# A change to a kernel

A Trainium2 kernel in raw Bass. Each change is traced through the code before it is run; then its result is given, and at the end why.

## The inputs

From the reference program:

~~~python
D_MODEL = 1024
BATCH = 1
SEQ = 512
DEPTH = 1
GRID_W = 64
CTX_LEN = 256
D_A = D_MODEL
HEAD_A = 64
H_A = D_A // HEAD_A
R_W = 64
R_A = 64
R_G = 128
SHIFT_W = 3
GN_EPS = 64e-5
D_B = D_MODEL
CHUNK = 128
G_B = 8
C_B = D_B // G_B
N_EXP = 16
CAP_FACTOR = 2
D_FF = 2 * D_MODEL
N_RWKV = 3 * D_A + 2 * R_W + 2 * R_A + R_G
N_IN = N_RWKV + 2 * D_B + 2 * D_MODEL
ALPHA = (2 * DEPTH) ** 0.25
BETA = (8 * DEPTH) ** -0.25
LN_EPS = 1e-5
_first_inputs = first_inputs
_narrow_inputs = first_inputs
DEPTH_2 = 2
N_EVEN = (DEPTH_2 + 1) // 2
N_ODD = DEPTH_2 // 2
EPS = 1e-6
DA_HEADS = 4
DA_HEAD_DIM = 64
DA_WIDTH = DA_HEADS * 2 * DA_HEAD_DIM
Q_BLOCK = 128
T5_BUCKETS = 32
T5_MAX_DIST = 128
LRU_WIDTH = D_MODEL // 2
LRU_BLOCKS = 8
LRU_BLOCK = LRU_WIDTH // LRU_BLOCKS
CONV_W = 4
CONV_PAD = (2, 1)
LRU_C = 8.0
EVEN_IN = 4 * DA_WIDTH + 2 * LRU_WIDTH
EVEN_MIX = DA_WIDTH + LRU_WIDTH
NA_HEADS = 16
NA_HEAD_DIM = 64
NA_WIDTH = NA_HEADS * NA_HEAD_DIM
NA_WIN_R = 8
NA_WIN_C = 16
def setup_inputs(seed=0):
    out = dict(first_inputs(seed))
    for name, value in second_inputs(seed + 1).items():
        if name != "x":
            out[name + "_2"] = value
    return out
def setup_inputs(seed=0):
    import zlib
    import numpy as np
    out = dict(_drawn_inputs(seed))
    spreads = {}
    factors = {'ada_b_2': 6.959,
     'norm_g_2': 8.0,
     'final_g_2': 8.519,
     't5_table_2': 8.0,
     'da_lam_2': 8.0,
     'da_subln_g_2': 8.0,
     'lru_conv_b_2': 8.0,
     'lru_w_a_2': 3.358,
     'lru_b_a_2': 47.69,
     'lru_b_x_2': 8.0,
     'na_rpb_2': 8.0}
    for name, (base, spread) in spreads.items():
        noise = np.random.default_rng([zlib.crc32(name.encode()), seed]).standard_normal(out[name].shape)
        drawn = base * np.exp(spread * noise) if base else spread * noise
        out[name] = __import__('jax').numpy.asarray(drawn.astype(out[name].dtype))
    for name, factor in factors.items():
        out[name] = (out[name] * factor).astype(out[name].dtype)
    return out
~~~

## The kernel

This version passes the check below. Parts that the changes do not touch are left out, as marked.

~~~python
from contextlib import ExitStack
import concourse.bass as bass
import numpy as np
from concourse import mybir
F32 = mybir.dt.float32
ALU = mybir.AluOpType
ACT = mybir.ActivationFunctionType
AX = mybir.AxisListType
P = 128
T, TC, D = 512, 256, 1024
TA = T + TC
KT = D // P
NX, NC_ = T // P, TC // P
NT = NX + NC_
HEAD = 64
# ... lines 16 to 19 left out
N_EXP, CAP, D_FF = 16, 64, 2048
class Steps:
    def __init__(self, eng, sem, base=0):
        self.eng, self.sem, self.base, self.n = eng, sem, base, 0
    def then(self, ins):
        self.n += 1
        return ins.then_inc(self.sem, 1)
    def settle(self):
        self.eng.wait_ge(self.sem, self.base + self.n)
    def last(self, ins):
        self.then(ins)
        self.settle()
class Core:
    def __init__(self, nc, A, stack):
        self.nc, self.A, self.stack = nc, A, stack
        self.bank = [stack.enter_context(nc.psum_tensor(f"bank{i}", [P, 512], F32)) for i in range(8)]
        self.ident = self.sb("ident", [P, P])
# ... lines 37 to 42 stand in the diff
        self.mod = self.sb("mod", [P, 96, 3])
    def hold(self, eng, name):
        eng.sem_inc(self.held[name], 1)
    def sb(self, name, shape, stack=None):
        return (stack or self.stack).enter_context(self.nc.sbuf_tensor(name, shape, F32))
    def sem(self, name):
        return self.nc.alloc_semaphore(name)
def stage_constants(k):
    nc, A = k.nc, k.A
    zeroed, loaded, turned, copied = (k.sem("const_" + x) for x in "zeroed loaded turned copied".split())
    with ExitStack() as s, nc.Block() as block:
# ... lines 54 to 80 left out
        def _(pe):
            pe.wait_ge(k.ident_made, 3)
            pe.wait_ge(loaded, 16 * len(loads))
            pe.transpose(k.bank[0][:, 0:112], rows1[:], k.ident[0:112, 0:112]).then_inc(turned, 1)
            pe.transpose(k.bank[1][:, 0:70], rows2[:], k.ident[0:70, 0:70]).then_inc(turned, 1)
        @block.vector
        def _(dve):
# ... lines 88 to 90 left out
                b = slice(HEAD * h, HEAD * h + HEAD)
                own.then(dve.memset(k.head_ones[b, b], 1.0))
            dve.wait_ge(turned, 1)
# ... lines 94 to 116 stand in the diff
        sd = k.sb("sd", [P, NT], s)
# ... lines 118 to 124 stand in the diff
                for i, c in enumerate((A["c"][0], A["c_ctx"], A["c_2"][0])):
# ... lines 126 to 157 stand in the diff
                act.activation(hT[:, j, T:TA], k.bank[2 + 2 * (j % 2)][:, 0:TC], ACT.Identity,
                               scale=sc[:, j, 1:2], bias=k.mod[:, j, 1:2]).then_inc(S["moved_c"], 1)
        @block.vector
        def _(dve):
            own = Steps(dve, own_d)
            dve.memset(eps[:], LN_EPS).then_inc(S["stats"], 1)
            dve.wait_ge(S["x_in"], 32)
            for t in range(NT):
                for h in range(2):
                    own.then(dve.bn_stats(st[:, t, h, :], xt[:, t, h * 512:(h + 1) * 512]))
            own.settle()
            for t in range(NT):
                dve.bn_aggr(mv[:, t, :], st[:, t, :, :]).then_inc(S["stats"], 1)
            dve.wait_ge(S["std"], 1)
            own.last(dve.reciprocal(rs[:], sd[:]))
# ... lines 173 to 183 stand in the diff
                dve.wait_ge(S["turned"], 2 * j + 1)
                dve.tensor_scalar(hT[:, j, 0:T], k.bank[1 + 2 * (j % 2)][:], sc[:, j, 0:1], k.mod[:, j, 0:1],
                                  ALU.mult, ALU.add).then_inc(S["moved_x"], 1)
        @block.tensor
# ... lines 188 to 211 stand in the diff
                    pe.wait_ge(S["moved_x"], j - 1)
                    pe.wait_ge(S["moved_c"], j - 1)
                for t in range(NT):
                    b = 1 + 2 * (j % 2) + (t >= NX)
                    o = (t if t < NX else t - NX) * P
                    last = pe.transpose(k.bank[b][:, o:o + P], xt[:, t, j * P:(j + 1) * P], k.ident[:])
                    if t in (NX - 1, NT - 1):
                        last.then_inc(S["turned"], 1)
def shifted(own, dve, parts, w):
# ... lines 221 to 225 left out
    own.settle()
    for dst, z, n in parts:
        own.then(dve.scalar_tensor_tensor(dst[:, 0:n - 1], z[:, 1:n], w[2], dst[:, 0:n - 1], ALU.mult, ALU.add))
    own.settle()
def stage_low_rank(k, hT, th, da, sg):
    nc, A = k.nc, k.A
    loaded, mm, shift_done = (k.sem("lr_" + x) for x in "loaded mm shift_done".split())
    PER = 6
# ... lines 234 to 242 stand in the diff
            for f in range(3):
                for b, lo, n in ((2 * f, 0, T), (2 * f + 1, T, TC)):
                    for j in range(KT):
# ... lines 246 to 251 stand in the diff
            for f in range(3):
# ... lines 253 to 258 stand in the diff
            for d in range(2):
                act.activation(th[:, d, :], z[HEAD * d:HEAD * d + HEAD, 0, :], ACT.Tanh)
            act.wait_ge(shift_done, 2 * PER)
            for d in range(2):
# ... lines 263 to 268 stand in the diff
LEVELS = 5
def scan_masks(k, s):
    nc = k.nc
    m = dict(
# ... lines 273 to 277 left out
    made = k.sem("mask_made")
# ... lines 279 to 317 left out
def stage_scan(k, hT, th, da, sg, ya, spare):
    nc, A = k.nc, k.A
    bank = k.bank
# ... lines 321 to 324 left out
    S = {n: k.sem("scan_" + n) for n in names}
    own_d, own_p = k.sem("scan_dve"), k.sem("scan_pool")
    OWN_D, OWN_P = 23, 13
    with ExitStack() as s:
# ... lines 329 to 338 left out
        eps = k.sb("gn_eps", [P, 1], s)
# ... lines 340 to 348 left out
        eb = k.sb("eb", [P, 2, TA], s)
        e3 = k.sb("e3", [P, T], s)
# ... lines 351 to 363 stand in the diff
        V, B, K = 0, 6, 18
        w_rkv = A["w_in"][0, :, 0:3 * D].rearrange("(i p) (s n c) -> p i s n c", p=P, s=3, n=KT)
        taps = A["shift_conv"][0, :, 0:3 * D].rearrange("w (s n c) -> n w s c", s=3, n=KT)
# ... lines 367 to 370 left out
        w2 = A["w2"][0].rearrange("d r (n c) -> n r d c", c=P)
# ... lines 372 to 384 left out
        def _(sp):
            def load(dst, src, sem):
                sp.dma_start(dst, src).then_inc(S[sem], 16)
# ... lines 388 to 420 left out
        def _(pe):
# ... lines 422 to 497 left out
            half = [slice(0, HEAD), slice(HEAD, P)]
# ... lines 499 to 670 left out
        def _(act):
# ... lines 672 to 703 left out
            with act.Fori(0, KT) as j:
# ... lines 705 to 716 left out
                for g in range(0, 8, 2):
                    act.wait_ge(S["tok_turned"], j * 8 + g + 1)
                    n = min(4, 30 - 4 * g)
                    f(tok[:, 4 * g:4 * g + n, :], bank[(4 + g) % 8][:, 0:n * P].rearrange("p (i c) -> p i c", c=P), ACT.Copy)\
                        .then_inc(S["tok_act"], 1)
                def x0(n):
                    act.wait_ge(S["x0_turned"], j * 6 + n + 1)
# ... lines 724 to 730 stand in the diff
                for n in range(0, STEPS, 2):
                    x0(n)
# ... lines 733 to 926 left out
def stage_merge(k, hT, ya, x1):
    nc, A = k.nc, k.A
    bank = k.bank
    RING = 3
    U0, V0, G0 = N_RWKV, N_RWKV + D, N_RWKV + 2 * D
    w_in = lambda c: A["w_in"][0, :, c:c + 512]
    chunks = [w_in(V0), w_in(V0 + 512), w_in(U0), w_in(U0 + 512)] + [w_in(G0 + 512 * i) for i in range(4)]
# ... lines 934 to 941 left out
    at = {o[:2]: i for i, o in enumerate(outs)}
# ... lines 943 to 945 left out
    S = {n: k.sem("mg_" + n) for n in names}
    w_loaded = [k.sem(f"mg_w{i}") for i in range(RING)]
    own_d = k.sem("mg_dve")
    with ExitStack() as s, nc.Block() as block:
        ring = [k.sb(f"mg_ring{i}", [P, KT, 512], s) for i in range(RING)]
# ... lines 951 to 954 left out
        sb_row = k.sb("sb_row", [1, 8, P], s)
        gain = k.sb("gain", [P, 2, D], s)
        row = k.sb("gt1_row", [P, D], s)
        diag = k.sb("mg_diag", [P, KT, P], s)
        eps = k.sb("mg_eps", [P, 1], s)
        st = k.sb("mg_st", [P, NX, 2, 6], s)
        mv = k.sb("mg_mv", [P, NX, 2], s)
        rs = k.sb("mg_rs", [P, NX], s)
        v = x1
        sw = gates[:, 0:2, :].rearrange("p a (g q) -> p (a g) q", q=P)
# ... lines 965 to 975 stand in the diff
            sp.wait_ge(S["v_normed"], NX)
            sp.dma_start(gain[:, 0, :], A["ln1_g"][0].partition_broadcast(P)).then_inc(S["ln1_in"], 16)
            sp.dma_start(gain[:, 1, :], A["ln1_b"][0].partition_broadcast(P)).then_inc(S["ln1_in"], 16)
            sp.wait_ge(S["moved_dve"], nth[at["b", 7]])
            sp.dma_start(xt, A["x"][0].rearrange("(n p) d -> p n d", p=P)).then_inc(S["x_in"], 16)
# ... lines 981 to 994 stand in the diff
                if c is not None and (i == 0 or outs[i - 1][2] != c):
                    pe.wait_ge(w_loaded[c % RING], 16 * (c // RING + 1))
                w = ring[c % RING] if c is not None else None
                f = slice(n % 4 * P, n % 4 * P + P)
                if kind == "v":
                    for j in range(KT):
                        last = mm(o, hT[:, j, f], w[:, j, :], start=(j == 0), stop=(j == KT - 1))
                elif kind in ("u", "gate"):
                    for j in range(KT):
                        last = mm(o, w[:, j, f], hT[:, j, 0:T], start=(j == 0), stop=(j == KT - 1))
                elif kind == "mix":
                    if n == 0:
                        pe.wait_ge(S["w_moved"], 2)
# ... lines 1008 to 1033 left out
                    pe.sem_inc(S["used"], 1)
# ... lines 1035 to 1055 left out
        def _(dve):
# ... lines 1057 to 1060 left out
                dve.tensor_copy(swT[:, 4 * i:4 * i + 4, :], bank[7][:].rearrange("p (g q) -> p g q", g=4)).then_inc(S["w_moved"], 1)
# ... lines 1062 to 1083 left out
            for i, (kind, n, _) in enumerate(outs):
# ... lines 1085 to 1089 left out
                        dve.tensor_copy(row[:, 512 * h:512 * h + 512], bank[7][:]).then_inc(S["row_moved"], 1)
# ... lines 1091 to 1103 left out
                else:
                    t, c = n % NX, slice(n // NX * 512, n // NX * 512 + 512)
                    dve.tensor_tensor(x1[:, t, c], o, row[:, c], ALU.mult).then_inc(S["moved_dve"], 1)
                    dve.wait_ge(S["moved_dve"], nth[i])
                    own.then(dve.scalar_tensor_tensor(x1[:, t, c], xt[:, t, c], ALPHA, x1[:, t, c], ALU.mult, ALU.add))
            own.settle()
            dve.wait_ge(S["ln1_in"], 32)
            norm(x1, 1, S["res"])
def norm_rows(dve, own, x, st, mv, rs, stats, std, n_std, center=True):
# ... lines 1113 to 1115 left out
    own.settle()
    for t in range(NX):
# ... lines 1118 to 1124 stand in the diff
    own_d, own_p = k.sem("rt_dve"), k.sem("rt_pool")
    affinity = nc.dram_tensor("affinity_dram", [N_EXP, T], F32).ap()
    with ExitStack() as s, nc.Block() as block:
        w = k.sb("router_w", [P, KT, N_EXP], s)
        hT = k.sb("h2T", [P, KT, T], s)
        st = k.sb("rt_st", [P, NX, 2, 6], s)
        mv = k.sb("rt_mv", [P, NX, 2], s)
        rs = k.sb("rt_rs", [P, NX], s)
        eps = k.sb("rt_eps", [P, 1], s)
        top = k.sb("rt_top", [P, NX], s)
        total = k.sb("rt_total", [P, NX], s)
        affT = k.sb("affT", [N_EXP, T], s)
        rows = k.sb("aff_rows", [P, N_EXP, T], s)
# ... lines 1138 to 1150 stand in the diff
            own.last(pool.memset(lt[:], 1.0))
            pool.affine_select(out=lt[:], in_=lt[:], compare_op=ALU.is_ge, fill=0.0, base=-1,
                               pattern=[[-1, P]], channel_multiplier=1).then_inc(S["lt_made"], 1)
        @block.scalar
        def _(act):
            act.wait_ge(S["stats"], NX + 1)
            act.activation(rs[:], mv[:, :, 1], ACT.Sqrt, bias=eps[:, 0:1]).then_inc(S["std"], 1)
            for j in range(0, KT, 2):
                act.wait_ge(S["turned"], j + 1)
                act.activation(hT[:, j, :], bank[j % 4][:], ACT.Identity, scale=sc2[:, j:j + 1],
                               bias=k.mod[:, 3 * KT + j, 0:1]).then_inc(S["moved"], 1)
# ... lines 1162 to 1167 stand in the diff
                if j >= 4:
                    pe.wait_ge(S["moved" if j % 2 == 0 else "normed"], (j // 2 - 1) if j % 2 == 0 else NX + j // 2 - 1)
                for t in range(NX):
                    if j == 0:
                        pe.wait_ge(S["normed"], t + 1)
                    last = pe.transpose(bank[j % 4][:, t * P:t * P + P], xn[:, t, j * P:j * P + P], k.ident[:])
                last.then_inc(S["turned"], 1)
            pe.wait_ge(S["w_in"], 16)
            pe.wait_ge(S["moved"], KT // 2)
            pe.wait_ge(S["normed"], NX + KT // 2)
            for n in range(NX):
                for j in range(KT):
                    last = pe.matmul(bank[4][:, n * N_EXP:n * N_EXP + N_EXP], hT[:, j, n * P:n * P + P], w[:, j, :],
                                     start=(j == 0), stop=(j == KT - 1))
            last.then_inc(S["logits"], 1)
            pe.wait_ge(S["aff_done"], 1)
# ... lines 1184 to 1189 stand in the diff
            dve.memset(eps[:], LN_EPS).then_inc(S["stats"], 1)
            own.last(dve.tensor_scalar(sc2[:], k.mod[:, 4 * KT:5 * KT, 0], 1.0, None, ALU.add))
            norm_rows(dve, own, x1, st, mv, rs, S["stats"], S["std"], 1)
            for t in range(NX):
                dve.tensor_scalar(xn[:, t, :], x1[:, t, :], mv[:, t, 0:1], rs[:, t:t + 1],
                                  ALU.subtract, ALU.mult).then_inc(S["normed"], 1)
            for j in range(1, KT, 2):
                dve.wait_ge(S["turned"], j + 1)
                dve.tensor_scalar(hT[:, j, :], bank[j % 4][:], sc2[:, j:j + 1], k.mod[:, 3 * KT + j, 0:1],
                                  ALU.mult, ALU.add).then_inc(S["normed"], 1)
# ... lines 1200 to 1209 left out
            dve.tensor_copy(affT[:], bank[5][0:N_EXP, :]).then_inc(S["a_moved"], 1)
# ... lines 1211 to 1214 left out
            for n in range(NX):
                for e in range(N_EXP):
                    a = aff[:, n, e:e + 1]
                    if n:
                        own.then(dve.tensor_scalar(cmp[:, 0, 0:n * P], rows[:, e, 0:n * P], a, 0.0, ALU.is_ge, ALU.add,
                                                   part[:, 0, n, e:e + 1]))
                    own.then(dve.tensor_scalar(cmp[:, 0, n * P:T], rows[:, e, n * P:T], a, 0.0, ALU.is_gt, ALU.add,
                                               part[:, 1, n, e:e + 1]))
                    own.then(dve.scalar_tensor_tensor(cmp[:, 1, n * P:n * P + P], rows[:, e, n * P:n * P + P], a, lt[:],
                                                      ALU.is_equal, ALU.mult, part[:, 2, n, e:e + 1]))
# ... lines 1225 to 1248 stand in the diff
        gplaceT = k.sb("gplaceT", [P, T], s)
        xe = k.sb("xe", [P, KT, P], s)
        sil = k.sb("sil", [P, 2, 512], s)
        hid = k.sb("hid", [P, 2, 512], s)
        hidT = k.sb("hidT", [P, D_FF // P, P], s)
        y = k.sb("ex_y", [P, D], s)
# ... lines 1255 to 1257 left out
        row = k.sb("gt2_row", [P, D], s)
        st = k.sb("ex_st", [P, NX, 2, 6], s)
        mv = k.sb("ex_mv", [P, NX, 2], s)
        rs = k.sb("ex_rs", [P, NX], s)
        eps = k.sb("ex_eps", [P, 1], s)
        gain = ring[0][:, 0:2 * D].rearrange("p (a d) -> p a d", a=2)
# ... lines 1264 to 1276 stand in the diff
        def _(pool):
            pool.iota(iota_i[:], pattern=[[1, CAP]], base=0, channel_multiplier=0).then_inc(S["iota_made"], 1)
            pool.memset(acc[:], 0.0).then_inc(S["iota_made"], 1)
        @block.tensor
# ... lines 1281 to 1287 stand in the diff
                    pe.wait_ge(S["diag_made"], 8)
                for j in range(4):
                    last = mm(bank[7][:, j * P:j * P + P], k.ones[:], diag[:, j, :], start=True, stop=True)
                last.then_inc(S["row_mm"], 1)
            pe.wait_ge(S["row_moved"], 2)
            def both(q, i, out, lhs, cols, width, first, last):
                r = None
# ... lines 1295 to 1305 stand in the diff
                    pe.wait_ge(S["gx_moved"], q * 2 + 2)
                else:
                    pe.wait_ge(S["hidT_made"], q * NF + f)
                for i in range(4):
                    r = pe.transpose(bank[4][:, i * P:i * P + P], hid[:, f % 2, i * P:i * P + P], k.ident[:])
                r.then_inc(S["hid_turned"], 1)
            with pe.Fori(0, PAIRS) as q:
# ... lines 1313 to 1317 left out
                pe.wait_ge(S["added"], q * 8)
# ... lines 1319 to 1349 left out
                for n in range(NX):
                    for h in range(2):
                        o = 2 * n + h
                        if o >= 2:
                            pe.wait_ge(S["added"], q * 8 + o - 1)
# ... lines 1355 to 1357 left out
        def _(act):
            with act.Fori(0, PAIRS) as q:
                for half in range(2):
                    act.wait_ge(S["gathered"], q * 2 + half + 1)
                    for j in range(4):
                        t = 4 * half + j
                        r = act.activation(xe[:, t, :], turn_bank(half)[:, j * P:j * P + P], ACT.Identity,
# ... lines 1365 to 1371 stand in the diff
                        act.wait_ge(S["hid_turned"], q * NF + f)
                        act.activation(hidT[:, 4 * f - 4:4 * f, :].rearrange("p a c -> p (a c)"), bank[4][:],
                                       ACT.Copy).then_inc(S["hidT_made"], 1)
# ... lines 1375 to 1381 stand in the diff
            act.activation(rs[:], mv[:, :, 1], ACT.Sqrt, bias=eps[:, 0:1]).then_inc(S["std"], 1)
        @block.vector
        def _(dve):
            own = Steps(dve, own_d)
            for h in range(2):
                if h:
                    dve.wait_ge(S["row_mm"], 1)
                for j in range(4):
                    dve.tensor_scalar(diag[:, j, :], k.ident[:], k.mod[:, 5 * KT + 4 * h + j, 0:1], None,
                                      ALU.mult).then_inc(S["diag_made"], 1)
                dve.wait_ge(S["row_mm"], h + 1)
                dve.tensor_copy(row[:, 512 * h:512 * h + 512], bank[7][:]).then_inc(S["row_moved"], 1)
# ... lines 1394 to 1398 left out
            with dve.Fori(0, PAIRS) as q:
                dve.wait_ge(S["gathered"], q * 2)
                dve.wait_ge(S["turned_p"], q)
                pick = lambda m: m[:, :, bass.ds(q * 2, 2)].unsqueeze(3).to_broadcast(every)
                dve.tensor_tensor(place[:], iota[:].unsqueeze(1).unsqueeze(1).to_broadcast(every), pick(rank),
                                  ALU.is_equal).then_inc(S["places_made"], 1)
                dve.wait_ge(S["places_made"], q * 2 + 1)
                dve.tensor_tensor(gplace[:], place[:], pick(aff), ALU.mult).then_inc(S["places_made"], 1)
                dve.wait_ge(S["turned_p"], q + 1)
# ... lines 1408 to 1414 stand in the diff
                    else:
                        dve.wait_ge(S["hid_turned"], q * NF)
                    dve.tensor_tensor(hid[:, f % 2, :], sil[:, f % 2, :], bank[2 + f % 2][:], ALU.mult).then_inc(S["hid_made"], 1)
                dve.wait_ge(S["added"], q * 8)
                for o in range(8):
                    n, c = o // 2, slice(512 * (o % 2), 512 * (o % 2) + 512)
                    dve.wait_ge(S["scattered"], q * 8 + o + 1)
                    dve.tensor_tensor(acc[:, n, c], acc[:, n, c], turn_bank(o % 2)[:], ALU.add).then_inc(S["added"], 1)
            dve.wait_ge(S["added"], 8 * PAIRS)
# ... lines 1424 to 1440 left out
DA_HEADS, LRU_C, LAM_INIT = 4, 8.0, 0.8 - 0.6
# ... lines 1442 to 1447 left out
def stage_rms_mod(k, x, hT, layer):
    nc, bank = k.nc, k.bank
    base = 48 + 24 * layer
    S = {n: k.sem(f"rms{layer}_" + n) for n in "eps_made square std normed turned moved_d moved_a gain_made".split()}
    own_d = k.sem(f"rms{layer}_dve")
    with ExitStack() as s, nc.Block() as block:
        xn = k.sb(f"rms{layer}_xn", [P, NX, D], s)
        ss = k.sb(f"rms{layer}_ss", [P, NX], s)
        eps = k.sb(f"rms{layer}_eps", [P, 1], s)
        gain = k.sb(f"rms{layer}_gain", [P, KT], s)
        @block.scalar
        def _(act):
# ... lines 1460 to 1465 left out
            for j in range(0, KT, 2):
                act.wait_ge(S["turned"], j + 1)
                act.activation(hT[:, j, :], bank[j % 4][:], ACT.Identity, scale=gain[:, j:j + 1],
                               bias=k.mod[:, base + j, 2:3]).then_inc(S["moved_a"], 1)
# ... lines 1470 to 1489 left out
                dve.tensor_scalar(xn[:, n, :], x[:, n, :], ss[:, n:n + 1], None, ALU.mult).then_inc(S["normed"], 1)
# ... lines 1491 to 1494 left out
def stage_project_out(k, mixT, x, w_out, layer):
    nc, bank = k.nc, k.bank
    base = 48 + 24 * layer + 2 * KT
    S = {n: k.sem(f"po{layer}_" + n) for n in "w0_in w1_in diag_made row_mm row_moved made gated".split()}
    own_d = k.sem(f"po{layer}_dve")
    with ExitStack() as s, nc.Block() as block:
        w = k.sb(f"po{layer}_w", [P, 2, KT, 512], s)
        diag = k.sb(f"po{layer}_diag", [P, KT, P], s)
        row = k.sb(f"po{layer}_row", [P, 2, 512], s)
# ... lines 1504 to 1531 left out
                dve.tensor_copy(row[:, h, :], bank[6 + h][:]).then_inc(S["row_moved"], 1)
# ... lines 1533 to 1540 left out
def stage_even_mixer(k, hT, mixT):
    nc, A, bank = k.nc, k.A, k.bank
# ... lines 1543 to 1545 left out
    S = {n: k.sem("ev_" + n) for n in names}
# ... lines 1547 to 1549 left out
    W = T + 2 + 1
    bias_rows = nc.dram_tensor("t5_rows_dram", [DA_HEADS, 2 * T], F32)
    w_in = A["even_w_in_2"][0].rearrange("(i p) (s n c) -> n s p i c", p=P, s=6, n=4)
    starts = t5_starts()
    with ExitStack() as s, nc.Block() as block:
        tab = k.sb("t5_tab", [DA_HEADS, 32], s)
        rows = k.sb("t5_rows", [DA_HEADS, 2 * T], s)
        skew = k.sb("t5_skew", [P, DA_HEADS, 7 * P], s)
        bias = k.sb("t5_bias", [P, DA_HEADS, 7 * P], s)
# ... lines 1559 to 1564 left out
        eps = k.sb("ev_eps", [P, 1], s)
# ... lines 1566 to 1836 left out
NA_HEADS, ROWS, COLS, WIN = 16, T // HEAD, HEAD, 16
def stage_odd_mixer(k, hT, mixT):
    nc, A, bank = k.nc, k.A, k.bank
    PAIRS, M = NA_HEADS // 2, 2 * ROWS - 2
    names = """rpb_in zeroed table_made table_stored mask_made bias_in bias_masked proj qk_moved v_moved g_moved
        logits scored top_done e_done p_done turned pT_moved pv mixed""".split()
    S = {n: k.sem("na_" + n) for n in names}
# ... lines 1844 to 1849 left out
    w_in = A["odd_w_in_2"][0].rearrange("(i p) (s n c) -> n s p i c", p=P, s=4, n=PAIRS)
    with ExitStack() as s, nc.Block() as block:
# ... lines 1852 to 1854 left out
        bias = k.sb("na_bias", [P, 2, M, COLS], s)
# ... lines 1856 to 1879 left out
        def _(pool):
# ... lines 1881 to 1883 left out
            for r in range(2):
                rows = slice(HEAD * r, HEAD * r + HEAD)
# ... lines 1886 to 2013 left out
def stage_final(k, x, out):
    nc, A = k.nc, k.A
    S = {n: k.sem("fin_" + n) for n in "g_in eps_made square std scaled done stored".split()}
    own_d = k.sem("fin_dve")
    with ExitStack() as s, nc.Block() as block:
        gain = k.sb("final_gain", [P, D], s)
        sq = k.sb("fin_sq", [P, NX, D], s)
        ss = k.sb("fin_ss", [P, NX], s)
        eps = k.sb("fin_eps", [P, 1], s)
# ... lines 2023 to 2045 left out
def two_block_program(nc, A, out):
    with ExitStack() as stack:
        k = Core(nc, A, stack)
        x = k.sb("x1", [P, NX, D])
# ... lines 2050 to 2060 left out
            stage_merge(k, hT, ya, x)
        with nc.cleanup_on_exit(), ExitStack() as moe:
            xn = k.sb("xn", [P, NX, D], moe)
# ... lines 2064 to 2071 stand in the diff
        stage_even_mixer(k, hT, mixT)
        stage_project_out(k, mixT, x, A["even_w_out_2"][0], 0)
        stage_rms_mod(k, x, hT, 1)
# ... lines 2075 to 2092 left out
~~~

## The check

Each version is built for the chip and then run in the instruction-level simulator with its race detector on. The run must end, and the outputs must be finite and agree with the reference within bounds. A version can fail by a data race, a semaphore race, a deadlock, NaN or inf, wrong values, a read of memory that it has not written, or a refusal by the build. The simulator fills memory that was never written with NaN and refuses most reads of bytes that still belong to an earlier tile. The race detector takes semaphore waits and drains, with what follows from them, as order. Queue order serves between TensorE's matmuls and transposes, except in the row-tile case below; on another engine it does not order a compute instruction's write after an earlier compute instruction's read, whatever the distance. It also counts as data races, when nothing orders them, two engines on one PSUM bank and 32-partition quadrant, reads included; two matmuls from different row tiles of one tiling mode into one bank and quadrant; and two Pool instructions in which different Q7 cores both read or both write the same 16 partitions, the cores being counted from each operand's start partition. A wait on an engine's compute instruction covers its earlier compute instructions. Most reads of SBUF or PSUM bytes last written under another tensor's name are refused, padding included.

## Change 1, to the kernel above

~~~diff
--- before.py
+++ after.py
@@ -37,6 +37,8 @@
         self.ones = self.sb("ones", [P, P])
         self.head_ones = self.sb("head_ones", [P, P])
         self.cols1 = self.sb("cols1", [P, 112])
+        self.sT = self.sb("silu_c", [P, KT, 32])
+        self.sel = self.sb("cond_rows", [P, 3])
         self.cols2 = self.sb("cols2", [P, 70])
         self.ident_made = self.sem("ident_made")
         self.held = {n: self.sem("held_" + n) for n in ("pe", "pool")}
@@ -94,23 +96,64 @@
             dve.tensor_copy(k.cols1[:], k.bank[0][:, 0:112]).then_inc(copied, 1)
             dve.wait_ge(turned, 2)
             dve.tensor_copy(k.cols2[:], k.bank[1][:, 0:70]).then_inc(copied, 1)
+class Conditioning:
+    W = 512
+    def __init__(self, k, s, name, chunks, ring, row_banks, mod_bank):
+        self.k, self.chunks, self.ring, self.row_banks = k, chunks, ring, row_banks
+        n = len(chunks) * self.W // P
+        self.out = k.bank[mod_bank][:, 0:3 * n].rearrange("p (n c) -> p n c", c=3)
+        self.row = k.sb(name + "_row", [P, 2, self.W], s)
+        self.w_in = [k.sem(f"{name}_w{i}") for i in range(len(ring))]
+        self.used, self.row_moved, self.turned, self.added = (k.sem(f"{name}_{x}") for x in "used row_moved turned added".split())
+    def load(self, sp):
+        R = len(self.ring)
+        for i, (w, c) in enumerate(self.chunks):
+            if i >= R:
+                sp.wait_ge(self.used, i - R + 1)
+            sp.dma_start(self.ring[i % R].rearrange("p (j n) -> p j n", j=KT),
+                         w.rearrange("(p j) n -> p j n", j=KT)[:, :, c:c + self.W]).then_inc(self.w_in[i % R], 16)
+    def products(self, pe):
+        k, R = self.k, len(self.ring)
+        def to_channels(i):
+            pe.wait_ge(self.row_moved, i + 1)
+            for f in range(self.W // P):
+                last = pe.matmul(self.out[:, i * self.W // P + f, :], self.row[:, i % 2, f * P:f * P + P], k.sel[:],
+                                 start=True, stop=True)
+            last.then_inc(self.turned, 1)
+        for i in range(len(self.chunks)):
+            pe.wait_ge(self.w_in[i % R], 16 * (i // R + 1))
+            if i >= 2:
+                pe.wait_ge(self.row_moved, i - 1)
+            w = self.ring[i % R].rearrange("p (j n) -> p j n", j=KT)
+            for j in range(KT):
+                g = 32 * (j % 4)
+                last = pe.matmul(k.bank[self.row_banks[i % 2]][g:g + 32, :], k.sT[:, j, :], w[:, j, :],
+                                 start=(j < 4), stop=(j >= 4), skip_group_check=True)
+            last.then_inc(self.used, 1)
+            if i:
+                to_channels(i - 1)
+        to_channels(len(self.chunks) - 1)
+    def move_rows(self, act):
+        for i in range(len(self.chunks)):
+            act.wait_ge(self.used, i + 1)
+            if i >= 2:
+                act.wait_ge(self.turned, i - 1)
+            act.activation(self.row[:, i % 2, :], self.k.bank[self.row_banks[i % 2]][:], ACT.Copy).then_inc(self.row_moved, 1)
+    def add_bias(self, dve, at, bias):
+        n = len(self.chunks) * self.W // P
+        dve.wait_ge(self.turned, len(self.chunks))
+        dve.tensor_tensor(self.k.mod[:, at:at + n, :], self.out, self.k.cols1[:, bias:bias + n].unsqueeze(2).to_broadcast([P, n, 3]),
+                          ALU.add).then_inc(self.added, 1)
 def stage_modulated_norm(k, hT):
     nc, A = k.nc, k.A
-    W, RING = 512, 4
-    chunks = [(A["ada_w"][0], n) for n in range(6 * D // W)]
-    chunks += [(A["ada_w_2"][l], n) for l in range(2) for n in range(3 * D // W)]
-    NCH, FT = len(chunks), W // P
-    names = """c_in x_in pad_made c_silu sel_made mm row_moved mod_mm stats std normed turned moved_x moved_c scaled""".split()
+    RING = 4
+    names = "c_in x_in pad_made c_silu sel_made stats std normed turned moved_x moved_c scaled".split()
     S = {n: k.sem("n1_" + n) for n in names}
-    w_in = [k.sem(f"n1_w_in{i}") for i in range(RING)]
     own_d, own_p = k.sem("n1_dve"), k.sem("n1_pool")
-    EARLY = 2 * D // W
     with ExitStack() as s, nc.Block() as block:
         cT = k.sb("cT", [P, KT, 3], s)
-        sT = k.sb("sT", [P, KT, 32], s)
-        sel = k.sb("sel", [P, 3], s)
-        row = k.sb("mod_row", [P, 2, W], s)
-        ring = [k.sb(f"ada_ring{i}", [P, KT, W], s) for i in range(RING)]
+        ring = [k.sb(f"ada_ring{i}", [P, KT * 512], s) for i in range(RING)]
+        cond = Conditioning(k, s, "c1", [(A["ada_w"][0], c) for c in range(0, 2 * D, 512)], [r[:] for r in ring], (5, 6), 0)
         xt = k.sb("xt", [P, NT, D], s)
         st = k.sb("st", [P, NT, 2, 6], s)
         mv = k.sb("mv", [P, NT, 2], s)
@@ -118,7 +161,6 @@
         rs = k.sb("rs", [P, NT], s)
         eps = k.sb("eps", [P, 1], s)
         sc = k.sb("sc", [P, KT, 3], s)
-        mod_bank = k.bank[0][:, 0:288].rearrange("p (n c) -> p n c", c=3)
         @block.sync
         def _(sp):
             with nc.allow_non_contiguous_dma("three small vectors"):
@@ -126,32 +168,24 @@
                     sp.dma_start(cT[:, :, i], c.rearrange("(p j) -> p j", j=KT)).then_inc(S["c_in"], 16)
             sp.dma_start(xt[:, 0:NX, :], A["x"][0].rearrange("(n p) d -> p n d", p=P)).then_inc(S["x_in"], 16)
             sp.dma_start(xt[:, NX:NT, :], A["ctx"][0].rearrange("(n p) d -> p n d", p=P)).then_inc(S["x_in"], 16)
-            for i, (w, n) in enumerate(chunks):
-                if i >= RING:
-                    sp.wait_ge(S["mm"], i - RING + 1)
-                sp.dma_start(ring[i % RING][:], w.rearrange("(p j) n -> p j n", j=KT)[:, :, n * W:(n + 1) * W]).then_inc(w_in[i % RING], 16)
+            cond.load(sp)
         @block.gpsimd
         def _(pool):
             own = Steps(pool, own_p)
-            pool.memset(sT[:], 0.0).then_inc(S["pad_made"], 1)
-            own.last(pool.memset(sel[:], 0.0))
+            pool.memset(k.sT[:], 0.0).then_inc(S["pad_made"], 1)
+            own.last(pool.memset(k.sel[:], 0.0))
             for g in range(4):
-                own.last(pool.affine_select(out=sel[:], in_=sel[:], compare_op=ALU.not_equal, fill=1.0, base=-32 * g,
+                own.last(pool.affine_select(out=k.sel[:], in_=k.sel[:], compare_op=ALU.not_equal, fill=1.0, base=-32 * g,
                                             pattern=[[-1, 3]], channel_multiplier=1))
             pool.sem_inc(S["sel_made"], 1)
         @block.scalar
         def _(act):
             act.wait_ge(S["c_in"], 48)
             act.wait_ge(S["pad_made"], 1)
-            act.activation(sT[:, :, 0:3], cT[:], ACT.Silu).then_inc(S["c_silu"], 1)
-            for i in range(NCH):
-                act.wait_ge(S["mm"], i + 1)
-                if i >= 2:
-                    act.wait_ge(S["mod_mm"], i - 1)
-                act.activation(row[:, i % 2, :], k.bank[5 + i % 2][:], ACT.Copy).then_inc(S["row_moved"], 1)
-                if i == EARLY - 1:
-                    act.wait_ge(S["stats"], NT + 1)
-                    act.activation(sd[:], mv[:, :, 1], ACT.Sqrt, bias=eps[:, 0:1]).then_inc(S["std"], 1)
+            act.activation(k.sT[:, :, 0:3], cT[:], ACT.Silu).then_inc(S["c_silu"], 1)
+            cond.move_rows(act)
+            act.wait_ge(S["stats"], NT + 1)
+            act.activation(sd[:], mv[:, :, 1], ACT.Sqrt, bias=eps[:, 0:1]).then_inc(S["std"], 1)
             for j in range(KT):
                 act.wait_ge(S["turned"], 2 * j + 2)
                 act.wait_ge(S["scaled"], 1)
@@ -173,11 +207,8 @@
             for t in range(NT):
                 dve.tensor_scalar(xt[:, t, :], xt[:, t, :], mv[:, t, 0:1], rs[:, t:t + 1],
                                   ALU.subtract, ALU.mult).then_inc(S["normed"], 1)
-            dve.wait_ge(S["mod_mm"], NCH)
-            for o, c in ((0, 0), (48, 64)):
-                own.then(dve.tensor_tensor(k.mod[:, o:o + 48, :], mod_bank[:, o:o + 48, :],
-                                           k.cols1[:, c:c + 48].unsqueeze(2).to_broadcast([P, 48, 3]), ALU.add))
-            own.settle()
+            cond.add_bias(dve, 0, 0)
+            dve.wait_ge(cond.added, 1)
             dve.tensor_scalar(sc[:], k.mod[:, KT:2 * KT, :], 1.0, None, ALU.add).then_inc(S["scaled"], 1)
             dve.wait_ge(S["scaled"], 1)
             for j in range(KT):
@@ -188,24 +219,7 @@
         def _(pe):
             pe.wait_ge(S["c_silu"], 1)
             pe.wait_ge(S["sel_made"], 1)
-            def to_channels(i):
-                pe.wait_ge(S["row_moved"], i + 1)
-                for f in range(FT):
-                    o = i * FT + f
-                    last = pe.matmul(mod_bank[:, o, :], row[:, i % 2, f * P:f * P + P], sel[:], start=True, stop=True)
-                last.then_inc(S["mod_mm"], 1)
-            for i in range(NCH):
-                pe.wait_ge(w_in[i % RING], 16 * (i // RING + 1))
-                if i >= 2:
-                    pe.wait_ge(S["row_moved"], i - 1)
-                for j in range(KT):
-                    g = 32 * (j % 4)
-                    last = pe.matmul(k.bank[5 + i % 2][g:g + 32, :], sT[:, j, :], ring[i % RING][:, j, :],
-                                     start=(j < 4), stop=(j >= 4), skip_group_check=True)
-                last.then_inc(S["mm"], 1)
-                if i:
-                    to_channels(i - 1)
-            to_channels(NCH - 1)
+            cond.products(pe)
             pe.wait_ge(S["normed"], NT)
             for j in range(KT):
                 if j >= 2:
@@ -234,9 +248,12 @@
     with ExitStack() as s, nc.Block() as block:
         w = k.sb("w_low", [P, KT, 3 * P], s)
         z = k.sb("z_low", [P, 3, TA], s)
+        ring = [k.sb(f"c2_ring{i}", [P, KT * 512], s) for i in range(4)]
+        cond = Conditioning(k, s, "c2", [(A["ada_w"][0], c) for c in range(2 * D, 6 * D, 512)], [r[:] for r in ring], (6, 7), 0)
         @block.sync
         def _(sp):
             sp.dma_start(w[:], A["w_in"][0, :, 3 * D:N_RWKV].rearrange("(j p) n -> p j n", p=P)).then_inc(loaded, 16)
+            cond.load(sp)
         @block.tensor
         def _(pe):
             pe.wait_ge(loaded, 16)
@@ -246,6 +263,8 @@
                         last = pe.matmul(k.bank[b][:, 0:n], w[:, j, f * P:(f + 1) * P], hT[:, j, lo:lo + n],
                                          start=(j == 0), stop=(j == KT - 1))
                 last.then_inc(mm, 1)
+            pe.wait_ge(shift_done, PER)
+            cond.products(pe)
         @block.vector
         def _(dve):
             own = Steps(dve, shift_done)
@@ -253,6 +272,7 @@
                 dve.wait_ge(mm, f + 1)
                 shifted(own, dve, [(z[:, f, 0:T], k.bank[2 * f][:], T), (z[:, f, T:TA], k.bank[2 * f + 1][:, 0:TC], TC)],
                         [k.cols2[:, 61 + 3 * i + f:62 + 3 * i + f] for i in range(3)])
+            cond.add_bias(dve, 2 * KT, 2 * KT)
         @block.scalar
         def _(act):
             act.wait_ge(shift_done, 1 * PER)
@@ -263,6 +283,7 @@
                 act.activation(da[:, d, :], z[HEAD * d:HEAD * d + HEAD, 1, :], ACT.Copy)
             act.wait_ge(shift_done, 3 * PER)
             act.activation(sg[:], z[:, 2, 0:T], ACT.Sigmoid)
+            cond.move_rows(act)
 FWD_TILES = [4, 5, 0, 1, 2, 3]
 BWD_TILES = [5, 4, 3, 2, 1, 0]
 STEPS = NT
@@ -351,13 +372,14 @@
         eh = k.sb("eh", [P, 2, NT], s)
         g2 = k.sb("g2", [P, 2, NT], s)
         rkr = k.sb("rkr", [P, T], s)
-        tok = spare[:].rearrange("p n d -> p (n d)")[:, 0:30 * P].rearrange("p (i c) -> p i c", c=P)
+        spare_tiles = spare[:].rearrange("p n (i c) -> p (n i) c", c=P)
+        tok = spare_tiles[:, 0:30, :]
         part = k.sb("part", [P, 4, 2, 2, 4, P], s)
         ssj = part[:, 2, 0, 0].rearrange("p i t -> p (i t)")
         X = k.sb("X", [P, 2, 2, 2, P], s)
         XT = k.sb("XT", [P, 4, 2, 2, P], s)
         pm = k.sb("pm", [P, 2, 4, P], s)
-        rn = k.sb("rn", [P, 2, P], s)
+        rn = spare_tiles[:, 30:32, :]
         U = k.sb("U", [P, 2, P], s)
         Z = k.sb("Z", [P, 2, P], s)
         yj = k.sb("yj", [P, T], s)
@@ -724,7 +746,7 @@
                     f(X[:, n % 2], bank[4 + n % 2][:].rearrange("p (d h t) -> p d h t", d=2, h=2), ACT.Copy).then_inc(S["x0_done"], 1)
                 def negated(n):
                     act.wait_ge(S["r_mm"], j * 6 + n + 1)
-                    f(rn[:], bank[6][:, 0:2 * P].rearrange("p (d v) -> p d v", d=2), ACT.Copy, scale=-1.0).then_inc(S["r_neg"], 1)
+                    f(rn, bank[6][:, 0:2 * P].rearrange("p (d v) -> p d v", d=2), ACT.Copy, scale=-1.0).then_inc(S["r_neg"], 1)
                 def solved(n):
                     act.wait_ge(S["u_mm"], j * 6 + n + 1)
                     f(U[:], bank[6][:, 2 * P:4 * P].rearrange("p (d v) -> p d v", d=2), ACT.Copy).then_inc(S["u_done"], 1)
@@ -965,11 +987,12 @@
         xt = gates[:, 0:2 * NX, :].rearrange("p (n a) t -> p n (a t)", n=NX)
         @block.sync
         def _(sp):
-            sp.dma_start(sw, A["sgu_w"][0].rearrange("g p q -> p g q")).then_inc(S["sgu_in"], 16)
-            sp.dma_start(sb_row[:], A["sgu_b"]).then_inc(S["sgu_in"], 16)
-            sp.dma_start(gain[:, 0, :], A["sgu_ln_g"][0].partition_broadcast(P)).then_inc(S["sgu_in"], 16)
-            sp.dma_start(gain[:, 1, :], A["sgu_ln_b"][0].partition_broadcast(P)).then_inc(S["sgu_in"], 16)
             for c, src in enumerate(chunks):
+                if c == 1:
+                    sp.dma_start(sw, A["sgu_w"][0].rearrange("g p q -> p g q")).then_inc(S["sgu_in"], 16)
+                    sp.dma_start(sb_row[:], A["sgu_b"]).then_inc(S["sgu_in"], 16)
+                    sp.dma_start(gain[:, 0, :], A["sgu_ln_g"][0].partition_broadcast(P)).then_inc(S["sgu_in"], 16)
+                    sp.dma_start(gain[:, 1, :], A["sgu_ln_b"][0].partition_broadcast(P)).then_inc(S["sgu_in"], 16)
                 if c >= RING:
                     sp.wait_ge(S["used"], c - RING + 1)
                 sp.dma_start(ring[c % RING][:], src.rearrange("(j p) n -> p j n", p=P)).then_inc(w_loaded[c % RING], 16)
@@ -981,14 +1004,15 @@
         @block.tensor
         def _(pe):
             mm = pe.matmul
-            pe.wait_ge(S["sgu_in"], 64)
-            for i in range(2):
-                if i:
-                    pe.wait_ge(S["w_moved"], i)
-                for g in range(4):
-                    last = pe.transpose(bank[7][:, g * P:g * P + P], sw[:, 4 * i + g, :], k.ident[:])
-                last.then_inc(S["w_turned"], 1)
             for i, (kind, n, c) in enumerate(outs):
+                if (kind, n) == ("u", 0):
+                    pe.wait_ge(S["sgu_in"], 64)
+                    for i in range(2):
+                        if i:
+                            pe.wait_ge(S["w_moved"], i)
+                        for g in range(4):
+                            last = pe.transpose(bank[7][:, g * P:g * P + P], sw[:, 4 * i + g, :], k.ident[:])
+                        last.then_inc(S["w_turned"], 1)
                 o = bank[i % NB][:]
                 if i >= NB:
                     pe.wait_ge(S["moved_act" if mover[i - NB] == "act" else "moved_dve"], nth[i - NB])
@@ -1118,7 +1142,18 @@
         dve.bn_aggr(mv[:, t, :], st[:, t]).then_inc(stats, 1)
     dve.wait_ge(std, n_std)
     own.last(dve.reciprocal(rs[:], rs[:]))
-def stage_route(k, x1, xn, aff, rank, sc2):
+EX_RING = 6
+EX_CHUNKS = 4 * (D_FF // 512) + 2 * (D_FF // 512)
+def expert_chunks(A):
+    w1 = A["exp_w1"][0].rearrange("(q e) (j p) (f c) -> q e f p j c", e=2, p=P, c=512)
+    w3 = A["exp_w3"][0].rearrange("(q e) (j p) (f c) -> q e f p j c", e=2, p=P, c=512)
+    w2 = A["exp_w2"][0].rearrange("(q e) (f i p) d -> q e f p i d", e=2, p=P, i=4)
+    fs = range(D_FF // 512)
+    return [(w, e, f, 512) for f in fs for w in (w1, w3) for e in range(2)] + [(w2, e, f, D) for f in fs for e in range(2)]
+def load_expert_chunk(sp, chunks, ring, w_in, q, i):
+    w, e, f, width = chunks[i]
+    sp.dma_start(ring[i % EX_RING].rearrange("p (j c) -> p j c", c=width), w[q, e, f]).then_inc(w_in[i % EX_RING], 16)
+def stage_route(k, x1, xn, aff, rank, sc2, ring, w_in):
     nc, A, bank = k.nc, k.A, k.bank
     names = "w_in stats std normed turned moved logits shifted e_done aff_done a_turned a_moved stored spread lt_made".split()
     S = {n: k.sem("rt_" + n) for n in names}
@@ -1138,13 +1173,14 @@
         lt = k.sb("lt", [P, P], s)
         cmp = k.sb("rt_cmp", [P, 2, T], s)
         part = k.sb("rt_part", [P, 3, NX, N_EXP], s)
+        cond = Conditioning(k, s, "c3", [(A["ada_w_2"][l], c) for l in range(2) for c in range(0, 3 * D, 512)], ring, (6, 7), 0)
         @block.sync
         def _(sp):
             sp.dma_start(w[:], A["router_w"][0].rearrange("(j p) e -> p j e", p=P)).then_inc(S["w_in"], 16)
-            sp.wait_ge(S["a_moved"], 1)
-            sp.dma_start(affinity, affT[:]).then_inc(S["stored"], 16)
-            sp.wait_ge(S["stored"], 16)
-            sp.dma_start(rows[:], affinity.partition_broadcast(P)).then_inc(S["spread"], 16)
+            cond.load(sp)
+            for i in range(EX_RING):
+                sp.wait_ge(cond.used, len(cond.chunks) - EX_RING + i + 1)
+                load_expert_chunk(sp, expert_chunks(A), ring, w_in, 0, i)
         @block.gpsimd
         def _(pool):
             own = Steps(pool, own_p)
@@ -1162,6 +1198,11 @@
             act.wait_ge(S["shifted"], 1)
             for n in range(NX):
                 act.activation(aff[:, n, :], aff[:, n, :], ACT.Exp, accum_out=total[:, n:n + 1]).then_inc(S["e_done"], 1)
+            act.wait_ge(S["a_moved"], 1)
+            act.dma_start(affinity, affT[:]).then_inc(S["stored"], 16)
+            act.wait_ge(S["stored"], 16)
+            act.dma_start(rows[:], affinity.partition_broadcast(P)).then_inc(S["spread"], 16)
+            cond.move_rows(act)
         @block.tensor
         def _(pe):
             for j in range(KT):
@@ -1184,6 +1225,7 @@
             for n in range(NX):
                 last = pe.transpose(bank[5][0:N_EXP, n * P:n * P + P], aff[:, n, :], k.ident[:])
             last.then_inc(S["a_turned"], 1)
+            cond.products(pe)
         @block.vector
         def _(dve):
             own = Steps(dve, own_d)
@@ -1225,24 +1267,19 @@
                     own.settle()
             own.last(dve.tensor_tensor(rank[:], part[:, 0], part[:, 1], ALU.add))
             own.last(dve.tensor_tensor(rank[:], rank[:], part[:, 2], ALU.add))
-def stage_experts(k, x1, xn, aff, rank, sc2):
+            cond.add_bias(dve, 6 * KT, 8 * KT)
+def stage_experts(k, x1, xn, aff, rank, sc2, ring, w_in):
     nc, A, bank = k.nc, k.A, k.bank
-    PAIRS, RING, NF = N_EXP // 2, 6, D_FF // 512
-    CHUNKS = 4 * NF + 2 * NF
+    PAIRS, RING, CHUNKS, NF = N_EXP // 2, EX_RING, EX_CHUNKS, D_FF // 512
     assert CHUNKS % RING == 0
     names = """places_made place_moved gathered gx_moved turned_p hid_made hid_turned hidT_made y_moved scattered added
         diag_made row_mm row_moved ln2_in stats std iota_made iota_done""".split()
     S = {n: k.sem("ex_" + n) for n in names}
-    slots_free = k.sem("ex_slots_free")
+    used = k.sem("ex_used")
     silu_done = k.sem("ex_silu_done")
-    w_in = [k.sem(f"ex_w{i}") for i in range(RING)]
     own_d = k.sem("ex_dve")
-    w1 = A["exp_w1"][0].rearrange("(q e) (j p) (f c) -> q e f p j c", e=2, p=P, c=512)
-    w3 = A["exp_w3"][0].rearrange("(q e) (j p) (f c) -> q e f p j c", e=2, p=P, c=512)
-    w2 = A["exp_w2"][0].rearrange("(q e) (f i p) d -> q e f p i d", e=2, p=P, i=4)
-    chunks = [(w, e, f) for f in range(NF) for w in (w1, w3) for e in range(2)] + [(w2, e, f) for f in range(NF) for e in range(2)]
+    chunks = expert_chunks(A)
     with ExitStack() as s, nc.Block() as block:
-        ring = [k.sb(f"ex_ring{i}", [P, KT * 512], s) for i in range(RING)]
         acc = k.sb("ex_acc", [P, NX, D], s)
         place = k.sb("place", [P, NX, 2, CAP], s)
         gplace = k.sb("gplace", [P, NX, 2, CAP], s)
@@ -1264,13 +1301,18 @@
         turn_bank = lambda half: bank[4 + 3 * half]
         @block.sync
         def _(sp):
-            with sp.Fori(0, PAIRS) as q:
-                for i, (w, e, f) in enumerate(chunks):
-                    sp.wait_ge(slots_free, q * CHUNKS + i + 1)
-                    inner = dict(c=512) if w is not w2 else dict(c=D)
-                    sp.dma_start(ring[i % RING][:].rearrange("p (j c) -> p j c", **inner),
-                                 w[q, e, f]).then_inc(w_in[i % RING], 16)
-            sp.wait_ge(slots_free, RING + PAIRS * CHUNKS)
+            def load(q, i):
+                sp.wait_ge(used, q * CHUNKS + i - RING + 1)
+                load_expert_chunk(sp, chunks, ring, w_in, q, i)
+            with sp.Fori(0, PAIRS - 1) as q:
+                for i in range(RING, CHUNKS):
+                    load(q, i)
+                for i in range(RING):
+                    sp.wait_ge(used, q * CHUNKS + CHUNKS - RING + i + 1)
+                    load_expert_chunk(sp, chunks, ring, w_in, q + 1, i)
+            for i in range(RING, CHUNKS):
+                load(PAIRS - 1, i)
+            sp.wait_ge(used, PAIRS * CHUNKS)
             sp.dma_start(gain[:, 0, :], A["ln2_g"][0].partition_broadcast(P)).then_inc(S["ln2_in"], 16)
             sp.dma_start(gain[:, 1, :], A["ln2_b"][0].partition_broadcast(P)).then_inc(S["ln2_in"], 16)
         @block.gpsimd
@@ -1281,7 +1323,6 @@
         def _(pe):
             mm = pe.matmul
             pe.wait_ge(S["diag_made"], 4)
-            pe.sem_inc(slots_free, RING)
             for h in range(2):
                 if h:
                     pe.wait_ge(S["row_moved"], 1)
@@ -1295,11 +1336,11 @@
                 for j in range(len(lhs)):
                     for e in range(2):
                         a = slice(HEAD * e, HEAD * e + HEAD)
-                        w = ring[(i + e) % RING][:].rearrange("p (j c) -> p j c", c=width)
+                        w = ring[(i + e) % RING].rearrange("p (j c) -> p j c", c=width)
                         r = mm(out[a, :], lhs[j][:, a], w[:, j, cols], start=(first and j == 0),
                                stop=(last and j == len(lhs) - 1), skip_group_check=True)
                         if j == len(lhs) - 1 and (width == 512 or cols.start):
-                            r.then_inc(slots_free, 1)
+                            r.then_inc(used, 1)
             def turn_hidden(q, f):
                 pe.wait_ge(S["hid_made"], q * NF + f + 1)
                 if f == 0:
@@ -1365,7 +1406,7 @@
                                            scale=sc2[:, t:t + 1], bias=k.mod[:, 3 * KT + t, 0:1])
                     r.then_inc(S["gx_moved"], 1)
                 for f in range(NF):
-                    act.wait_ge(slots_free, q * CHUNKS + RING + 4 * f + 2)
+                    act.wait_ge(used, q * CHUNKS + 4 * f + 2)
                     act.wait_ge(S["hid_made"], q * NF + f - 1 if f else q * NF)
                     act.activation(sil[:, f % 2, :], bank[f % 2][:], ACT.Silu).then_inc(silu_done, 1)
                     if f:
@@ -1375,7 +1416,7 @@
                 act.wait_ge(S["hid_turned"], q * NF + NF)
                 act.activation(hidT[:, 4 * NF - 4:4 * NF, :].rearrange("p a c -> p (a c)"), bank[4][:],
                                ACT.Copy).then_inc(S["hidT_made"], 1)
-                act.wait_ge(slots_free, q * CHUNKS + RING + CHUNKS)
+                act.wait_ge(used, q * CHUNKS + CHUNKS)
                 for h in range(2):
                     act.activation(y[:, 512 * h:512 * h + 512], bank[5 + h][:], ACT.Copy).then_inc(S["y_moved"], 1)
             act.wait_ge(S["stats"], NX + 1)
@@ -1408,7 +1449,7 @@
                 dve.wait_ge(S["scattered"], q * 8)
                 dve.tensor_copy(gplaceT[:], bank[5][:]).then_inc(S["place_moved"], 1)
                 for f in range(NF):
-                    dve.wait_ge(slots_free, q * CHUNKS + RING + 4 * f + 4)
+                    dve.wait_ge(used, q * CHUNKS + 4 * f + 4)
                     dve.wait_ge(silu_done, q * NF + f + 1)
                     if f >= 2:
                         dve.wait_ge(S["hid_turned"], q * NF + f - 1)
@@ -2064,8 +2105,10 @@
             aff = k.sb("aff", [P, NX, N_EXP], moe)
             rank = k.sb("rank", [P, NX, N_EXP], moe)
             sc2 = k.sb("sc2", [P, KT], moe)
-            stage_route(k, x, xn, aff, rank, sc2)
-            stage_experts(k, x, xn, aff, rank, sc2)
+            ring = [k.sb(f"ex_ring{i}", [P, KT * 512], moe)[:] for i in range(EX_RING)]
+            w_in = [k.sem(f"ex_w{i}") for i in range(EX_RING)]
+            stage_route(k, x, xn, aff, rank, sc2, ring, w_in)
+            stage_experts(k, x, xn, aff, rank, sc2, ring, w_in)
         hT = k.sb("h2T_mixer", [P, KT, T])
         mixT = k.sb("mixT", [P, KT, T])
         stage_rms_mod(k, x, hT, 0)
~~~

### Trace

1. The diff, hunk by hunk.
 - Core: adds `silu_c` [P,8,32] and `cond_rows` [P,3].
 - `Conditioning`: new class with a weight ring, two row banks, a mod bank, and semaphores `w_in`, `used`, `row_moved`, `turned`, `added`.
 - `stage_modulated_norm`: only 4 ada_w chunks, rows in banks 5 and 6, mod in bank 0.
 - `stage_low_rank`: 8 chunks, rows in banks 6 and 7, mod in bank 0, four ring tiles.
 - `stage_scan`: `rn` becomes tiles 30:32 of `spare`.
 - `stage_merge`: SGU loads are issued after chunk 0; SGU transposes move inside the `outs` loop at `("u", 0)`.
 - `stage_route`: 12 chunks in the expert ring, the affinity DMAs go to the scalar queue, the first six expert chunks are preloaded.
 - `stage_experts`: `slots_free` becomes `used` without the base RING; ring and `w_in` come from outside.

2. Mod columns. c1 has 4 chunks, n = 16, mod 0:16 with cols1 0:16. c2 has 8 chunks, n = 32, mod 16:48 with cols1 16:48. c3 has 12 chunks, n = 48, mod 48:96 with cols1 64:112. The removed code used (0,0) and (48,64), each 48 wide, so the union is the same. Largest output is 144 columns in bank 0, within 512.

3. `products`, by hand for c1. i=0 waits `w_in[0]` 16, writes bank 5 at partitions 0, 32, 64, 96; `start=(j < 4)` starts once per quadrant, and j = 4..7 accumulate in the same quadrants. The Trainium skill makes clearing per bank and quadrant, so the four groups do not disturb each other. i=1 writes bank 6, then `to_channels(0)` waits `row_moved` 1. i=2 waits `row_moved` 1 before bank 5 is reused. i=3, the last, waits `row_moved` 2. On ACT, row slot i%2 is rewritten only after `turned` i-1. No cycle appears. `sT` is zeroed by Pool and its first three columns written by ACT after `pad_made`; PE waits `c_silu` and `sel_made`. The tiles now live in Core, so later stages read them under the same names.

4. Low rank. Is bank 0 still read by DVE when c2 writes it? PE waits `shift_done` 6, and one `shifted` call counts PER = 6 with a bank read in each tap, so the f=0 reads of banks 0 and 1 are over. Banks 2 to 5 are not touched by c2. ACT reaches `move_rows` after waits that depend only on `mm` and DVE, so nothing hangs. The ring adds 64 KiB in a stage whose other printed tiles are about 21 KiB plus long-lived ones; no tight sum is visible.

5. Scan. `spare_tiles` is 4 × 8 = 32 tiles of 128; `tok` takes 0:30 and the scalar writer stops at `min(4, 30 - 4 * g)`, so `rn` in 30:32 is disjoint. The space moved out is 1024 bytes, while Core gains 1024 for `silu_c` and 12 for `cond_rows`. The full total cannot be formed from the printed lines.

6. Merge, loads. `c == 1` issues four SGU DMAs counting 64 on `sgu_in`, between chunk 0 and chunk 1, with no wait before them. `sw` lies in gates; PE reads it at `("u", 0)`, ahead of the gate products, so it is not yet overwritten.

7. Merge, PE loop. The outer line is `for i, (kind, n, c) in enumerate(outs):`. Under `if (kind, n) == ("u", 0):` stands `for i in range(2):`. Is that the same name? It is; Python gives the inner loop no scope of its own, so after it i is 1 for the rest of that trip. The following lines use i: `o = bank[i % NB][:]`, `if i >= NB:` and `outs[i - 1][2] != c`.

8. Numbers. The chunk list puts two v chunks first, and v uses n%4 tiles of `hT` with each, so v takes outputs 0..7 in that order and u0 would be output 8; the `outs` list itself is left out. Bank 7 serves the SGU transposes and the gate row, so a rotation of NB = 7 is the natural reading, though its line is also left out. Output 7 waits for the mover of output 0. Output 8 should wait `nth[1]` and write bank 8 % 7 = 1. With i = 1 the bank is 1 by coincidence, but `if i >= NB` is false, so the wait for the move of output 1 is skipped.

9. Does another wait order that move? PE waits `sgu_in` 64, which is DMA alone, and `w_moved` 1, whose increment is the DVE copy of bank 7 into `swT`, placed ahead of DVE's outs loop. Neither covers an ACT read of bank 1. The w_loaded wait is for chunk 2, which needs no `used` since c < RING. Output 7's wait covers only output 0 and anything earlier on that mover. So the PE write to bank 1 for u0 is unordered with the mover's read of output 1. In time the read is probably long finished, but no semaphore wait or drain says so, and between two engines the detector takes only such order, with what follows from it.

10. If NB were another value below 8, output 8 would land in bank 1 while its mover reads a different bank, which also breaks ordering or values. The lines that increment `used` are partly left out; a test there on `outs[i + 1]` with i = 1 could release a ring slot early as well. Both are additional to step 9, not needed for it.

11. Could the merge deadlock instead? DVE copies `swT` before its norm and outs loop. If v outputs are moved by ACT, as a norm of v ahead of the DVE loop suggests, PE passes all eight v outputs without DVE. The mover lines are left out; an early DVE mover would make PE and DVE wait on each other. The printed order favours ACT.

12. Route. c3 rows use banks 6 and 7 and mod uses bank 0, whose readers PE has waited for through `moved` KT/2 and `normed`. The handover waits `cond.used` 12-6+i+1 = 7..12 before filling ring slot i; condition chunk 6+i occupies that slot. ACT waits `a_moved`, then `stored` 16, before the broadcast read. Printed tiles total about 193 KiB with the 96 KiB ring, under 208.

13. Experts. Load i = 6 of q = 0 waits `used` 1; i = 23 waits 18; the next pair's i = 0 waits 19, its chunk 18 being the slot's last user. The final wait is 8·24. ACT waits 4f+2 and DVE 4f+4, the old values less RING. Counts hold.

14. Weighing. The conditioning split, ring handover and counts close. The shadowed `i` at the u0 trip drops a PSUM evacuation wait on every schedule, and the expected report is an unordered PE write against the mover's read of bank 1. A deadlock from a DVE mover, or wrong values from a shifted bank, are lesser possibilities.

Verdict before the run: it fails with a data race (chance of passing: 6 in 100).

### Result

The version failed with a data race.

~~~text
PsumBankConflict: PSUM bank conflict (core 0): PE WRITE(bank1) and the earlier Activation READ(bank1) both use PSUM bank 1, partitions 0-31, and nothing orders them: the earlier instruction is Activation instruction #583 and engine PE is only synchronized with Activation instructions through #582.
Prior Instruction I-3489 : ACT Activation wait:S[mg_made]>=2 out=[dt.float32@x1_set+1024:[[4096, 128], [1, 512]]] in=[dt.float32@bank1_set:[[512, 128], [1, 512]], 0, 1, 0] func=ActivationFunctionType.Gelu  update:S[mg_moved_act]++1
Current Instruction I-2954 :  PE Matmult wait:S[mg_w2]>=16 out=[dt.float32@bank1_set:[[512, 128], [1, 512]]] in=[dt.float32@hT_set:[[6144, 128], [1, 512]], dt.float32@mg_ring2_set:[[4096, 128], [1, 128]]] start_tensor_calc=True stop_tensor_calc=False tile_size=(128, 128) tile_position=(0, 0) 
~~~

## Trying a fix

Steps 7 to 9 found this. The PE write to bank 1 from `mg_ring2` is u0; the earlier Gelu read, Activation #583, moves output 1, and PE is ordered only through #582. Renaming the inner index keeps the outer `i`, restoring the skipped evacuation wait.

~~~diff
--- before.py
+++ after.py
@@ -1008,9 +1008,9 @@
                 if (kind, n) == ("u", 0):
                     pe.wait_ge(S["sgu_in"], 64)
-                    for i in range(2):
-                        if i:
-                            pe.wait_ge(S["w_moved"], i)
+                    for r in range(2):
+                        if r:
+                            pe.wait_ge(S["w_moved"], r)
                         for g in range(4):
-                            last = pe.transpose(bank[7][:, g * P:g * P + P], sw[:, 4 * i + g, :], k.ident[:])
+                            last = pe.transpose(bank[7][:, g * P:g * P + P], sw[:, 4 * r + g, :], k.ident[:])
                         last.then_inc(S["w_turned"], 1)
                 o = bank[i % NB][:]
~~~

With `i` intact at u0, `if i >= NB` holds for a likely NB of 7, and PE waits for the move of output 1 before writing its bank. No space changes. The Gelu mover of output 1 favours v outputs that ACT evacuates, so the late transposes should not deadlock. Route and experts may still hide a fault, but their printed handover counts close, so a pass is likely. Chance of passing: 83 in 100.

The patched version passed the check.

The pass confirms that renaming the inner counter mends the race; the patched version was not run on a chip. This cures the fault: the kernel's own evacuation wait is issued at the u0 trip again, with no order beyond the intended one. The late transposes and the other parts of the change stay. The forecast's NB of 7 rested on a left-out line and was marked likely.

## Why change 1 failed

The deciding rule, from the section on the check, is that two engines on one PSUM bank and quadrant need an order. Before the change, the same inner loop stood ahead of the `outs` loop, where rebinding the counter was harmless.

On a chip (not run), the Trainium skill's PSUM page says such an overlap raises `PSUM_COLLISION` and gives wrong data. Whether the Gelu lags far enough to overlap is not settled.

The trace in hindsight. Step 9 decided it, on the rebinding found in step 7; both hold. Step 4's sum of about 21 KiB left out `c2_row`, 4 KiB per partition, which `Conditioning` also allocates in that stage; the patched version passed, so nothing turned on it.

NB = 7 and Activation as mover rested on left-out lines. The Gelu on output 1 shows Activation as its mover. The bank numbers would be the same for any NB above 1, but the reported order, complete up to the instruction before that Gelu, fits output 7 waiting on output 0, which points to NB = 7. Step 10's shifted bank then does not arise. Its early release of a ring slot through `used` stays a guess, and the patched version restores the counter, so it cannot have that fault.

The patched version ran to its end, so the deadlock weighed in step 11 is not there. It keeps the counts of steps 12 and 13, and its pass bears them out.

To carry over. When a block with its own loop is moved inside another loop, compare the loop variable names and trace every later use of the outer counter in that trip. A bank index that agrees by modulo can hide a skipped `if i >= NB` wait.
